# A change to a kernel

A Trainium2 kernel in raw Bass for eight cores. Each change is traced through the code before it is run; then its result is given, and at the end why.

## The inputs

From the reference program:

~~~python
D_MODEL = 1024
BATCH = 8
SEQ = 2048
DEPTH = 2
CTX_LEN = 256
GRID_W = 64
NORM_EPS = 1e-6
N_HEADS = 8
N_KV_HEADS = 2
HEAD_DIM = 64
Q_GROUP = N_HEADS // N_KV_HEADS
Q_WIDTH = N_HEADS * HEAD_DIM
KV_WIDTH = N_KV_HEADS * HEAD_DIM
ROPE_THETA = 10000.0
AXIS_PAIRS = HEAD_DIM // 4
Q_BLOCK = 128
SC_WIDTH = 256
FOURIER_GROUPS = 4
FOURIER_WIDTH = 256
FOURIER_GROUP = FOURIER_WIDTH // FOURIER_GROUPS
POOL_WINDOWS = (2, 4, 8, 16)
POOL_WIDTH = 256
POOL_GROUP = POOL_WIDTH // len(POOL_WINDOWS)
N_BRANCHES = 4
D_FF = 2816
OFF_Q = 0
OFF_K = OFF_Q + Q_WIDTH
OFF_V = OFF_K + KV_WIDTH
OFF_SC = OFF_V + KV_WIDTH
OFF_F = OFF_SC + 3 * SC_WIDTH
OFF_P = OFF_F + FOURIER_WIDTH
OFF_G = OFF_P + POOL_WIDTH
IN_WIDTH = OFF_G + N_BRANCHES * D_MODEL
def setup_inputs(seed: int = 0) -> dict:
    key = jax.random.key(seed)
    ks = jax.random.split(key, 24)
    f32 = jnp.float32
    def nrm(k, shape, scale):
        return jax.random.normal(k, shape, f32) * scale
    L, D = DEPTH, D_MODEL
    return {
        "x": nrm(ks[0], (BATCH, SEQ, D), 1.0),
        "c": nrm(ks[1], (BATCH, D), 1.0),
        "ctx": nrm(ks[2], (BATCH, CTX_LEN, D), 1.0),
        "c_ctx": nrm(ks[3], (D,), 1.0),
        "w_mod": nrm(ks[4], (L, D, 6 * D), 0.5 * D ** -0.5),
        "b_mod": nrm(ks[5], (L, 6 * D), 0.02),
        "norm1": 1.0 + nrm(ks[6], (L, D), 0.02),
        "norm2": 1.0 + nrm(ks[7], (L, D), 0.02),
        "w_in": nrm(ks[8], (L, D, IN_WIDTH), D ** -0.5),
        "conv_sc": nrm(ks[9], (L, 3, SC_WIDTH), 3 ** -0.5),
        "qk_gain": 1.0 + nrm(ks[10], (L, 2, HEAD_DIM), 0.02),
        "pool_mat": nrm(ks[11], (L, len(POOL_WINDOWS), POOL_GROUP, POOL_GROUP), POOL_GROUP ** -0.5),
        "pool_scale": 1.0 + nrm(ks[12], (L, POOL_WIDTH), 0.02),
        "w_br_attn": nrm(ks[13], (L, Q_WIDTH, D), Q_WIDTH ** -0.5),
        "w_br_sc": nrm(ks[14], (L, SC_WIDTH, D), SC_WIDTH ** -0.5),
        "w_br_f": nrm(ks[15], (L, FOURIER_WIDTH, D), FOURIER_WIDTH ** -0.5),
        "w_br_p": nrm(ks[16], (L, POOL_WIDTH, D), POOL_WIDTH ** -0.5),
        "w_out": nrm(ks[17], (L, D, D), D ** -0.5),
        "w_up": nrm(ks[18], (L, D, 2 * D_FF), D ** -0.5),
        "w_conv_ffn": nrm(ks[19], (L, 3, 2 * D_FF), 3 ** -0.5),
        "w_down": nrm(ks[20], (L, D_FF, D), D_FF ** -0.5),
        "final_norm": 1.0 + nrm(ks[21], (D,), 0.02),
    }
~~~

## The kernel

This version passes the check below. Parts that the changes do not touch are left out, as marked.

~~~python
import contextlib
import numpy as np
import ml_dtypes
import concourse.bass as bass
import concourse.mybir as mybir
from concourse.bass_utils import run_bass_kernel_spmd
F32 = mybir.dt.float32
BF16 = mybir.dt.bfloat16
AF = mybir.ActivationFunctionType
ALU = mybir.AluOpType
D = 1024
SEQ = 2048
CTX = 256
NT = SEQ + CTX
# ... lines 15 to 50 left out
def _win_cols():
    cols = []
# ... lines 53 to 56 left out
        for part in range(3):
# ... lines 58 to 73 left out
def _consts():
# ... lines 75 to 79 left out
        half = (p // 16) % 2
# ... lines 81 to 92 left out
    for wi, w in enumerate((2, 4, 8, 16)):
        left, right = (w - 1) // 2, w // 2
        lo = np.maximum(t - left, 0)
# ... lines 96 to 115 left out
    rope = np.stack([np.cos(ang), np.sin(ang)], axis=1)
    rope = rope.reshape(128, 2, 4, 512).transpose(2, 0, 1, 3)
    def dft(N, wj, ni):
        nn = np.arange(1, N // 2 + 1, dtype=np.int64)
        prod = (np.outer(nn, nn) % N).astype(np.float64) * (2 * np.pi / N)
        sc = 1.0 / np.sqrt(64.0 * N)
# ... lines 122 to 127 left out
def _prep_shared(inp):
    f = lambda a: np.asarray(a, dtype=np.float32)
    cols = _win_cols()
# ... lines 131 to 159 left out
    cb, rope, dftl, dftc = _consts()
# ... lines 161 to 166 left out
def _smalls(inp, b):
# ... lines 168 to 187 left out
        for ch in range(2):
            for g in range(2):
                bd[g * 64:(g + 1) * 64, l, ch, g * 64:(g + 1) * 64] = pm[l, 2 * ch + g]
# ... lines 191 to 197 stand in the diff
    return [0, 1, 2, 3, 4] if l < DEPTH - 1 else [1, 2, 3, 4]
def tile_at(i):
    return 0 if i < 2 else 1 + (i - 2) // 4
def subtiles(t):
    return range(0, 2) if t == 0 else range(2 + 4 * (t - 1), 6 + 4 * (t - 1))
FOLDED = (1, 8)
FOLD_SCALE = (1.0 / np.sqrt(64.0 * CTX), 1.0 / np.sqrt(64.0 * SEQ))
def fold_block(g, i):
    c0, n = (0, CTX) if g == 0 else (CTX, SEQ)
# ... lines 207 to 210 left out
def segments(l):
    return [(0, CTX), (CTX, SEQ)] if l < DEPTH - 1 else [(CTX, SEQ)]
# ... lines 213 to 216 left out
    for ci, (t, j) in enumerate(att_chunks(l)):
# ... lines 218 to 221 left out
def braid(main, fill):
    out, done = [], 0
    for n, step in enumerate(main):
        out.append(step)
        upto = -(-len(fill) * (n + 1) // len(main))
        out += fill[done:upto]
        done = upto
    return out if main else fill
def squares_of(l, which, t):
    steps = [("square", l, which, t, 0)]
# ... lines 232 to 236 left out
def norm_between(l, which, tiles, lag, ahead, after):
    rows = []
    for n in range(len(tiles) + lag):
# ... lines 240 to 243 left out
        for step in braid(braid(main, rows), fill):
            yield step
        rows = []
        if fill:
            yield ("norm", l, which, tiles[n - 1])
# ... lines 249 to 255 stand in the diff
    return [("none",)] + steps
def heads(l, which, names):
    steps = []
    for n, name in enumerate(names):
        steps.append(("head", l, which) + name)
        if n:
            steps.append(("turn", l, which) + names[n - 1])
    return steps + [("turn", l, which) + names[-1], ("close", l, which)]
def beginning(t):
    steps = [("x_in", t, k) for k in range(8)]
# ... lines 266 to 272 left out
def order():
# ... lines 274 to 276 left out
    for step in norm_between(0, 0, range(5), 3, beginning, lambda m: entry(0, m)):
        yield step
    for l in range(DEPTH):
        full = tiles_of(l)
        if l:
# ... lines 282 to 292 stand in the diff
        for blk in (6, 7):
# ... lines 294 to 302 stand in the diff
            for i in subtiles(t)[::2]:
                yield ("xp", l, i)
        for seg in ([0], [1, 2, 3, 4]) if 0 in full else ([1, 2, 3, 4],):
# ... lines 306 to 312 left out
        for step in heads(l, "q", [(j, t) for j in range(4) for t in full]):
            yield step
        pairs = att_pairs(l)
        left = [(0, blk) for blk in range(8, 24)] + [(1, blk) for blk in range(24)] if l == 0 else []
# ... lines 317 to 319 left out
        for pi, (ci, t, j, kt, first, last) in enumerate(pairs):
# ... lines 321 to 336 left out
        left = []
        for c in range(6):
            for n, t in enumerate(full):
# ... lines 340 to 345 left out
                left = outs(c // 3, t) if c % 3 == 2 else []
        for n in range(len(full) + 2):
# ... lines 348 to 352 left out
            if n > 1:
                left = outs(2, full[n - 2])
# ... lines 355 to 357 left out
            left = []
# ... lines 359 to 368 left out
        for step in rows_of(l, 1, full[-1]):
            yield step
        for step in ffn_order(l, full):
# ... lines 372 to 400 left out
class Line:
    def __init__(self, sem, step):
        self.sem = sem
        self.step = step
        self.count = 0
class Book:
    def __init__(self):
        self.events = {}
    def tick(self, line, *event):
        line.count += line.step
        self.events[event] = (line, line.count)
        return line.sem, line.step
    def at(self, *event):
        line, count = self.events.get(event, (None, 0))
        return (line.sem if line else None), count
class Ring:
# ... lines 417 to 425 left out
    def claim(self, key, *freed_by, slot=None):
        if slot is None:
            slot = self.taken % self.in_turn
            self.taken += 1
        before = self.freed[slot]
        self.freed[slot] = freed_by
        self.slots[key] = slot
        return slot, before
    def slot(self, key):
        return self.slots.get(key, 0)
# ... lines 436 to 439 left out
    def wait_ge(self, sem, count):
        if self.e is None or sem is None or count <= self.seen.get(sem.name, 0):
            return
        self.seen[sem.name] = count
        self.e.wait_ge(sem, count)
class Dry:
    def then_inc(self, sem, step):
        return self
# ... lines 448 to 453 left out
    def tensor_tensor(self, *a, **k):
        return self
    def tensor_scalar(self, *a, **k):
        return self
    def scalar_tensor_tensor(self, *a, **k):
        return self
# ... lines 460 to 467 left out
def build_nc():
    nc = bass.Bass("TRN2", target_bir_lowering=False, dynamic_dma_scratch_size=8192)
    def din(name, shape, dt=F32):
        return nc.dram_tensor(name, list(shape), dt, kind="ExternalInput").ap()
# ... lines 472 to 488 left out
    with es:
# ... lines 490 to 494 left out
        big = sb("big", [128, 8, NT], BF16)
        pbuf = sb("pbuf", [128, 2, NT], BF16)
# ... lines 497 to 512 left out
        tmp = sb("tmp", [128, 4, 512], F32)
# ... lines 514 to 521 left out
        banks = [ps[:, i, :] for i in range(8)]
        def semaphore(name):
            return es.enter_context(nc.semaphore(name))
        const_in = [Line(semaphore(f"const_in{i}"), 16) for i in range(4)]
        x_in = [Line(semaphore(f"x_in{i}"), 16) for i in range(2)]
# ... lines 527 to 532 left out
        psum_full = Line(semaphore("psum_full"), 1)
        act_wrote = Line(semaphore("act_wrote"), 1)
        dve_wrote = Line(semaphore("dve_wrote"), 1)
# ... lines 536 to 539 left out
        tick, at = book.tick, book.at
        bank = Ring(8, in_turn=6)
# ... lines 542 to 546 left out
        query_temps = Ring(4)
# ... lines 548 to 557 left out
        xcs = bigf[:, 0:9 * 512].rearrange("p (t k s c) -> p t k s c", t=9, k=2, s=2)
# ... lines 559 to 569 left out
        def cols(t):
            return slice(TILE_C0[t], TILE_C0[t] + TILE_W[t])
# ... lines 572 to 606 left out
        def head_ring(hn):
            return head_temps if hn[1] == "k" else query_temps
        def head_temp(part, hn):
            n = head_ring(hn).slot((part, hn))
            return tmp[:, n + 2 if hn[1] == "k" else n, 0:TILE_W[hn[3]]]
# ... lines 612 to 615 left out
        def column(name, i):
            o = _off[name][0] + i
            return smalls[:, o:o + 1]
        def mod_column(l, part, k, s):
            return modT[:, l, part * 8 + k, s:s + 1]
        def h_written(l, which, t):
            return ("h_out", l, which, t, 7)
        def tensor_program(e, w):
            def x_in_(g, k):
# ... lines 625 to 633 left out
                ins.then_inc(*tick(psum_full, "x_tr", g, k))
            def mod(l, blk, at_bank):
# ... lines 636 to 645 left out
                ins.then_inc(*tick(psum_full, "mod_mm", l, blk))
            norms = []
            def sq(l, which, t, k):
                key = ("norm", l, which, t)
                if k == 0:
                    norms.append(t)
                    b, before = bank.claim(key, ("h_t", l, which, t, 7), slot=NORM_BANKS[len(norms) % 2])
                    for ev in before:
                        w.wait_ge(*at(*ev))
                    w.wait_ge(*at("cb"))
# ... lines 656 to 663 stand in the diff
            def head(l, which, j, t):
                hn = (l, which, j, t)
                W = TILE_W[t]
                key, half = (("win", l, 0), 0) if which == "k" else (("win", l, 6 + j // 2), j % 2)
                w.wait_ge(*at(*key))
                w.wait_ge(*at(*h_written(l, 0, t)))
                b, before = bank.claim(("head", hn), ("head_sq", hn), ("head_y", hn))
# ... lines 671 to 688 stand in the diff
                             stop=True).then_inc(*tick(psum_full, "head_rot", hn))
# ... lines 690 to 701 stand in the diff
            def f(l, half, t):
                key = ("win", l, 1)
                w.wait_ge(*at(*key))
                b, before = bank.claim(("f", l, half, t), ("f_out", l, half, t))
                for ev in before:
                    w.wait_ge(*at(*ev))
                project(b, key, half, t).then_inc(*tick(psum_full, "f_mm", l, half, t))
            def xcs_(l, g, i):
                w.wait_ge(*at("partners", l, g, i))
                b, before = bank.claim(("xcs", l, g, i), ("xcs_out", l, g, i))
                for ev in before:
                    w.wait_ge(*at(*ev))
                there, _ = fold_block(g, i)
                for k in range(2):
                    o = k * 256
                    e.matmul(banks[b][:, o:o + 256], pbuf[:, k, there], bdcs, start=k == 0, stop=False)
                    e.matmul(banks[b][:, o:o + 128], partners[:, g + i, k, :], bdc, start=False, stop=False)
                    ins = e.matmul(banks[b][:, o + 128:o + 256], partners[:, g + i, k, :], nsin, start=False, stop=k == 1)
# ... lines 720 to 726 stand in the diff
                for k in range(2):
                    e.matmul(banks[b][:, k:k + 1], bdc, pbuf[:, k, c0:c0 + 1], start=True, stop=True)
                for k in range(2):
                    for i in range(FOLDED[g]):
                        ins = e.matmul(banks[b][:, 2 + k:3 + k], xcs[:, g + i, k, 0, :], ones[:, 0:1], start=i == 0,
                                       stop=i == FOLDED[g] - 1)
                ins.then_inc(*tick(psum_full, "dft0_mm", l, g))
            def dft(l, g, q, i):
                W = (128, 256)[g]
                if i == 0:
                    for k in range(2):
# ... lines 738 to 744 stand in the diff
                    n = i * 2 + ii
                    for k, b in enumerate(DFT_BANKS):
                        for s in range(2):
                            ins = e.matmul(banks[b][:, s * 256:s * 256 + W], xcs[:, g + n, k, s, :], m[:, ii, s, :],
                                           start=n == s == 0, stop=s == 1 and n == FOLDED[g] - 1)
                ins.then_inc(*tick(psum_full, "dft_mm", l, g, q, i))
            def sc(l, ci, t):
# ... lines 752 to 756 left out
                project(b, key, ci % 2, t).then_inc(*tick(psum_full, "sc_mm", l, ci, t))
            def xp_(l, i):
# ... lines 759 to 769 left out
                ins.then_inc(*tick(psum_full, "xp_mm", l, i))
            def band(l, ch, i0):
                lo, hi = seg_range(tile_at(i0))
# ... lines 773 to 787 left out
                ins.then_inc(*tick(psum_full, "band_mm", l, ch, i0))
            def pm(l, ch, t):
# ... lines 790 to 795 left out
                e.matmul(banks[b][:, 0:TILE_W[t]], bdpm[:, ch, :], big[:, 2 + ch, cols(t)], start=True,
                         stop=True).then_inc(*tick(psum_full, "pm_mm", l, ch, t))
            def scores(l, pi):
                ci, t, j, kt, first, last = att_pairs(l)[pi]
                w.wait_ge(*at("head_out", (l, "k", 0, tile_at(kt))))
                w.wait_ge(*at("head_out", (l, "q", j, t)))
                for hh in range(2):
# ... lines 803 to 806 left out
                    e.matmul(banks[b][:, 0:TILE_W[t]], KT[rows, kt * 128:kt * 128 + 128], big[rows, j, cols(t)],
                             start=True, stop=True).then_inc(*tick(psum_full, "S", l, pi, hh))
            def values(l, pi):
# ... lines 810 to 823 left out
                ins.then_inc(*tick(psum_full, "values", l, pi))
            def gate(l, c, t, i):
# ... lines 826 to 831 left out
                project(b, key, i % 2, t).then_inc(*tick(psum_full, "gate_mm", l, c, t, i))
                b, before = bank.claim(("branch", l, c, t, i), ("gated", l, c, t, i))
# ... lines 834 to 836 left out
                w.wait_ge(*at(*key))
                wb = wring[:, weights.slot(key), 0:1280].rearrange("p (k c) -> p k c", k=10)
                kks = (range(0, 4), range(4, 6), range(6, 8), range(8, 10))[i]
# ... lines 840 to 846 stand in the diff
                    w.wait_ge(*at("pm_out", l, 1, t))
                for kk in kks:
                    ins = e.matmul(banks[b][:, 0:W], wb[:, kk, :], branch_in(kk)[:, cols(t)], start=kk == kks[0],
                                   stop=kk == kks[-1])
                ins.then_inc(*tick(psum_full, "branch_mm", l, c, t, i))
            def out(l, h, t, d):
                W = TILE_W[t]
                cs = Y_GROUPS[h]
                b, before = bank.claim(("out", l, h, t, d), ("out_add", l, h, t, d))
                for ev in before:
                    w.wait_ge(*at(*ev))
                for c in cs:
                    w.wait_ge(*at("wout", l, c))
                    w.wait_ge(*at("yt", l, c, t))
                    ins = e.matmul(banks[b][:, 0:W], wout[:, c % 3, d * 128:d * 128 + 128], ysum[:, c % 3, cols(t)],
                                   start=c == cs[0], stop=c == cs[-1])
                ins.then_inc(*tick(psum_full, "out_mm", l, h, t, d))
# ... lines 864 to 874 stand in the diff
                for n in range(0, len(js), 2):
                    w.wait_ge(*at("wdn", l, g, n // 2 if g == NGRP - 1 else 0))
                w.wait_ge(*at("act_out", l, js[-1], t))
                b, before = bank.claim(("down", l, g, t, d), ("down_add", l, g, t, d))
                for ev in before:
                    w.wait_ge(*at(*ev))
                for n, j in enumerate(js):
                    ins = e.matmul(banks[b][:, 0:W], down_w(l, g, n)[:, d * 128:d * 128 + 128],
                                   act_chunk(j)[:, cols(t)], start=n == 0, stop=j == js[-1])
                ins.then_inc(*tick(psum_full, "down_mm", l, g, t, d))
            def fin(t, k):
# ... lines 886 to 894 left out
                ins.then_inc(*tick(psum_full, "fin_tr", t, k))
# ... lines 896 to 900 left out
        def scalar_program(e, w):
# ... lines 902 to 925 left out
            def norm(l, which, t):
# ... lines 927 to 933 left out
            def head(l, which, j, t):
# ... lines 935 to 948 left out
                e.activation(out=ytp[:, s, 0:W], in_=banks[bank.slot(("head", hn))][:, 0:W], func=AF.Identity,
                             scale=column("qkg", l * 2 + (which == "k"))).then_inc(*tick(act_wrote, "head_y", hn))
            def turn(l, which, j, t):
                hn = (l, which, j, t)
                r = banks[bank.slot(("head_ss", hn))][:, 0:TILE_W[t]]
                w.wait_ge(*at("head_ss", hn))
# ... lines 955 to 957 left out
            def v(l, t):
# ... lines 959 to 964 left out
                src = banks[bank.slot(("v", l, t))][:, 0:nt * 128].rearrange("p (t s c) -> p t s c", t=nt, s=2)
                e.activation(out=vt[:, :, 0:3:2, :], in_=src,
                             func=AF.Identity).then_inc(*tick(act_wrote, "v_out", l, t))
            def f(l, half, t):
# ... lines 969 to 971 left out
                e.activation(out=pbuf[:, half, cols(t)], in_=banks[bank.slot(("f", l, half, t))][:, 0:TILE_W[t]],
                             func=AF.Identity).then_inc(*tick(act_wrote, "f_out", l, half, t))
            def xcs_(l, g, i):
                w.wait_ge(*at("xcs_mm", l, g, i))
                dst = xcs[:, g + i, :, :, :].rearrange("p k s c -> p (k s c)")
                src = banks[bank.slot(("xcs", l, g, i))][:, :]
                if i < FOLDED[g] - 1:
                    e.activation(out=dst, in_=src, func=AF.Identity).then_inc(*tick(act_wrote, "xcs_out", l, g, i))
                else:
                    e.activation(out=dst, in_=src, func=AF.Identity,
                                 scale=column("half", 0)).then_inc(*tick(act_wrote, "xcs_out", l, g, i))
            def dft0(l, g):
# ... lines 984 to 988 left out
                c0 = (0, CTX)[g]
# ... lines 990 to 993 left out
            def dft(l, g, q, i):
# ... lines 995 to 1000 left out
                elif g and l == 0:
                    w.wait_ge(*at("dft_out", l, 0, 0, 1))
                for k in range(2):
                    e.activation(out=tf[:, k, 0:W], in_=banks[DFT_BANKS[k]][:, 0:W], func=AF.Identity,
                                 bias=fbias[:, g, k:k + 1]).then_inc(*tick(act_wrote, "dft_even", l, g, q, k))
            def sc(l, ci, t):
                if ci % 3 == 2:
# ... lines 1008 to 1014 stand in the diff
            def xp_(l, i):
                w.wait_ge(*at("xp_mm", l, i))
                e.activation(out=xp[:, i:i + 2, :].rearrange("p t c -> p (t c)"), in_=banks[bank.slot(("xp", l, i))][:, :],
                             func=AF.Identity).then_inc(*tick(act_wrote, "xp_out", l, i))
            def band(l, ch, i0):
                w.wait_ge(*at("band_mm", l, ch, i0))
                dst = big[:, 2 + ch, i0 * 128:i0 * 128 + 256].rearrange("p (j n) -> p j n", j=2)
                src = banks[bank.slot(("band", l, ch, i0))][:, :].rearrange("p (j g n) -> p j g n", j=2, g=2)
                e.activation(out=dst[0:64], in_=src[0:64, :, 0, :],
# ... lines 1024 to 1030 stand in the diff
            def values(l, pi):
                ci, t, j, kt, first, last = att_pairs(l)[pi]
                W = TILE_W[t]
                s, before = probs.claim((l, pi), ("values", l, pi))
                w.wait_ge(*at("head_sin", (l, "q", 3, 4)))
# ... lines 1036 to 1050 left out
            def up(l, j, t, half):
# ... lines 1052 to 1055 left out
                w.wait_ge(*at("up_mm", l, j, t, half))
# ... lines 1057 to 1060 left out
            def conv(l, j, t):
                if j is not None:
                    W = TILE_W[t]
                    if j:
# ... lines 1065 to 1067 left out
                        w.wait_ge(*at(*h_written(l, 1, 4)))
# ... lines 1069 to 1092 left out
        def vector_program(e, w):
            e.memset(epsc[:, :], EPS).then_inc(*tick(dve_wrote, "eps"))
            def mod(l, blk, at_bank):
# ... lines 1096 to 1099 left out
                e.tensor_scalar(modT[:, l, blk * 2 + 1, :], b[:, 2:4], column("bmod", l * 48 + blk * 2 + 1), None,
                                ALU.add).then_inc(*tick(dve_wrote, "mod_out", l, blk))
            def vecs_(l, half):
                w.wait_ge(*at("mod_out", l, 23 if half else 7))
                if l:
                    w.wait_ge(*at(*h_written(l - 1, half, 4)))
# ... lines 1106 to 1110 left out
                ins.then_inc(*tick(dve_wrote, "vecs", l, half))
            def scale(l, which, t, p):
# ... lines 1113 to 1119 left out
                elif l:
                    w.wait_ge(*at("up_mm", l - 1, NFF - 1, t, 1))
# ... lines 1122 to 1124 left out
                for k in (2 * p, 2 * p + 1):
# ... lines 1126 to 1128 left out
                    e.scalar_tensor_tensor(tf[:, n, 0:W], resid(t, k), vecs[:, s, which, k:k + 1], r, ALU.mult,
                                           ALU.mult).then_inc(*tick(dve_wrote, "h_t", l, which, t, k))
                    w.wait_ge(*at("h_t", l, which, t, k))
                    e.tensor_scalar(hT[:, k, cols(t)], tf[:, n, 0:W], mod_column(l, which * 3, k, s), None,
                                    ALU.add).then_inc(*tick(dve_wrote, "h_out", l, which, t, k))
            open_head = []
# ... lines 1135 to 1142 stand in the diff
                w.wait_ge(*at("head_y", hn))
                _, before = head_ring(hn).claim(("head", hn), ("head_out", hn))
                for ev in before:
                    w.wait_ge(*at(*ev))
                t1 = head_temp("head", hn)
                if t:
# ... lines 1149 to 1163 stand in the diff
                hn = open_head.pop()
                j, t = hn[2:]
                W = TILE_W[t]
                w.wait_ge(*at("head_sum" if t else "head_copy", hn))
                w.wait_ge(*at("head_rstd", hn))
                if which == "q":
                    w.wait_ge(*at("pm_mm", l, 1, 4))
                elif t > 2:
                    w.wait_ge(*at("sq_mm", l, 0, 4, 7))
                e.tensor_tensor(head_dst(l, which, j, t), head_temp("head", hn),
                                banks[bank.slot(("head_ss", hn))][:, 0:W],
                                ALU.mult).then_inc(*tick(dve_wrote, "head_out", hn))
            def dft(l, g, q, i):
# ... lines 1177 to 1179 left out
                c0, n = ((0, CTX), (CTX, SEQ))[g]
                a, b = c0 + 1 + W * q, c0 + n - 1 - W * q
                for k in range(2):
                    odd = banks[DFT_BANKS[k]][:, 256:256 + W]
                    w.wait_ge(*at("dft_even", l, g, q, k))
                    e.tensor_tensor(big[:, 6 + k, a:a + W], tf[:, k, 0:W], odd,
                                    ALU.add).then_inc(*tick(dve_wrote, "dft_front", l, g, q, k))
                    w.wait_ge(*at("dft_front", l, g, q, k))
                    e.tensor_tensor(big[:, 6 + k, b:b - W:-1], tf[:, k, 0:W], odd,
                                    ALU.subtract).then_inc(*tick(dve_wrote, "dft_out", l, g, q, k))
            def sc(l, ci, t):
                if ci % 3 < 2:
                    return
                w.wait_ge(*at("sc_mm", l, ci, t))
# ... lines 1194 to 1218 stand in the diff
                src = banks[bank.slot(("band", l, ch, i0))][:, :].rearrange("p (j g n) -> p j g n", j=2, g=2)
                e.tensor_copy(dst[64:128], src[64:128, :, 1, :]).then_inc(*tick(dve_wrote, "band_hi", l, ch, i0))
# ... lines 1221 to 1226 stand in the diff
                w.wait_ge(*at("values", l, att_pairs(l).index((ci, t, j, 1, False, True))))
                lo, hi = slice(0, 64), slice(64, 128)
                b0, b1 = (banks[b] for b in O_BANKS[ci % 2])
                e.tensor_copy(tf[lo, m, 0:W], b0[hi, 0:W]).then_inc(*tick(dve_wrote, "den", l, ci, 0))
                e.tensor_copy(tf[hi, m, 0:W], b1[lo, 0:W]).then_inc(*tick(dve_wrote, "den", l, ci, 1))
                w.wait_ge(*at("den", l, ci, 1))
                e.reciprocal(tf[:, m, 0:W], tf[:, m, 0:W]).then_inc(*tick(dve_wrote, "den_inv", l, ci))
                w.wait_ge(*at("den_inv", l, ci))
                e.tensor_tensor(big[lo, j, cols(t)], b0[lo, 0:W], tf[lo, m, 0:W],
                                ALU.mult).then_inc(*tick(dve_wrote, "attended", l, ci, 0))
                e.tensor_tensor(big[hi, j, cols(t)], b1[hi, 0:W], tf[hi, m, 0:W],
                                ALU.mult).then_inc(*tick(dve_wrote, "attended", l, ci, 1))
            def gate(l, c, t, i):
# ... lines 1240 to 1245 left out
                if i == 0:
                    n, before = accs.claim((l, c, t), ("yt", l, c, t))
                    dst = rs[:, n, 0:W]
                else:
                    n, before = temps.claim(("gate", key), ("y_add", *key) if i < 3 else ("yt", l, c, t))
                    dst = tf[:, n, 0:W]
                for ev in before:
                    w.wait_ge(*at(*ev))
                e.tensor_tensor(dst, b[:, 0:W], g, ALU.mult).then_inc(*tick(dve_wrote, "gated", *key))
            def out(l, h, t, d):
# ... lines 1256 to 1261 left out
                e.scalar_tensor_tensor(r, banks[bank.slot(("out", l, h, t, d))][:, 0:W],
                                       mod_column(l, 2, d, int(t == 0)), r, ALU.mult,
                                       ALU.add).then_inc(*tick(dve_wrote, "out_add", l, h, t, d))
            act_left = []
            def conv(l, j, t):
                if j is not None:
                    W, c0 = TILE_W[t], TILE_C0[t]
                    left = int(t > 1)
                    right = int(0 < t < 4)
                    for half in range(2):
# ... lines 1272 to 1275 left out
                        e.scalar_tensor_tensor(c[:, 1 - left:W], u[:, c0 - left:c0 + W - 1] if left else u[:, c0:c0 + W - 1],
                                               column("wcf", o), c[:, 1 - left:W], ALU.mult,
                                               ALU.add).then_inc(*tick(dve_wrote, "conv_1", l, j, t, half))
                        w.wait_ge(*at("conv_1", l, j, t, half))
# ... lines 1280 to 1282 left out
                        e.scalar_tensor_tensor(c[:, 0:W - 1 + right], u[:, c0 + 1:c0 + W + right],
                                               column("wcf", o + 2), c[:, 0:W - 1 + right], ALU.mult,
                                               ALU.add).then_inc(*tick(dve_wrote, what, l, j, t))
                if act_left:
# ... lines 1287 to 1294 left out
                    e.tensor_tensor(act_chunk(kj)[:, cols(kt)], conv_tile(key, 0), conv_tile(key, 1),
                                    ALU.mult).then_inc(*tick(dve_wrote, "act_out", *key))
                if j is not None:
                    act_left.append((l, j, t))
            def down(l, g, t, d):
# ... lines 1300 to 1303 left out
                e.scalar_tensor_tensor(r, banks[bank.slot(("down", l, g, t, d))][:, 0:W],
                                       mod_column(l, 5, d, int(t == 0)), r, ALU.mult,
                                       ALU.add).then_inc(*tick(dve_wrote, "down_add", l, g, t, d))
            def fin(t, k):
# ... lines 1308 to 1312 left out
                e.scalar_tensor_tensor(tf[:, n, :], resid(t, k), column("fnorm", k),
                                       banks[bank.slot(("norm", DEPTH - 1, 2, t))][:, :], ALU.mult,
                                       ALU.mult).then_inc(*tick(dve_wrote, "h_t", DEPTH - 1, 2, t, k))
# ... lines 1316 to 1320 left out
        def pool_program(e, w):
            def load(key, dst_of, src):
# ... lines 1323 to 1325 left out
                e.dma_start(out=dst_of(wring[:, s, :]), in_=src).then_inc(*tick(weights_in[s], *key))
# ... lines 1327 to 1346 left out
            def head(l, which, j, t):
                hn = (l, which, j, t)
                W = TILE_W[t]
                if which == "k" and t == 0:
# ... lines 1351 to 1353 left out
                        w.wait_ge(*at("down_mm", l - 1, NGRP - 2, 4, 7))
                    e.memset(Vt[:, :, 64:128], 1.0).then_inc(*tick(pool_wrote, "v_ones", l))
                    e.dma_start(out=bdpm[:, :, :].rearrange("p a b -> p (a b)"),
# ... lines 1357 to 1370 stand in the diff
                win(l, blk)
            def fetch(l, c):
                win(l, 8 + 2 * c)
                win(l, 9 + 2 * c)
                load(("wbr", l, c), lambda dst: dst[:, 0:1280], wbr_d[l, c].rearrange("p k c -> p (k c)"))
# ... lines 1376 to 1390 left out
            def gate(l, c, t, i):
                W = TILE_W[t]
                key = (l, c, t, i)
                if i:
                    acc = rs[:, accs.slot((l, c, t)), 0:W]
                    part = tf[:, temps.slot(("gate", key)), 0:W]
                    w.wait_ge(*at("gated", *key))
                    if i < 3:
                        if i == 2:
                            w.wait_ge(*at("y_add", l, c, t, 1))
                        e.tensor_tensor(acc, acc, part, ALU.add).then_inc(*tick(pool_wrote, "y_add", *key))
                    else:
# ... lines 1403 to 1405 left out
                        e.tensor_tensor(ysum[:, c % 3, cols(t)], acc, part,
                                        ALU.add).then_inc(*tick(pool_wrote, "yt", l, c, t))
            def up(l, j, t, half):
# ... lines 1409 to 1413 left out
                if j == GROUPS[g][-1] and g < NGRP - 1:
# ... lines 1415 to 1418 left out
                    if g == 1:
                        w.wait_ge(*at("up_mm", l, 0, 4, 1))
# ... lines 1421 to 1437 left out
        def sync_program(e, w):
            e.dma_start(out=identf[:, :], in_=identf_d[:, :]).then_inc(*tick(const_in[2], "identf"))
            e.dma_start(out=smalls[:, :], in_=smalls_d[:, :]).then_inc(*tick(const_in[1], "smalls"))
            def x_load(g):
                n = 2 if g == 0 else 4
                src = ctx_d if g == 0 else x_d[(g - 1) * 512:g * 512, :]
                if g > 1:
                    w.wait_ge(*at("x_tr", g - 2, 7))
                e.dma_start(out=x_stage(g)[:, 0:n, :],
                            in_=src.rearrange("(t p) d -> p t d", p=128)).then_inc(*tick(x_in[g % 2], "x", g))
# ... lines 1448 to 1454 left out
            def turn(l, which, j, t):
                hn = (l, which, j, t)
                if t:
# ... lines 1458 to 1460 left out
                    e.dma_start(out=table(("rope", hn)), in_=rope_d[t - 1]).then_inc(*tick(line, "rope", hn))
            def dft(l, g, q, i):
                key = ("dft", l, g, q, i)
                line = claim_table(key, ("dft_mm", l, g, q, i))
                src = dftl_d[q, i] if g else dftc_d
                e.dma_start(out=fold_table(key), in_=src).then_inc(*tick(line, *key))
# ... lines 1467 to 1489 left out
        with nc.Block() as block:
            @block.sync
            def _(e):
                sync_program(e, Waiter(e))
            @block.tensor
            def _(e):
                tensor_program(e, Waiter(e))
            @block.scalar
            def _(e):
                scalar_program(e, Waiter(e))
            @block.vector
            def _(e):
                vector_program(e, Waiter(e))
            @block.gpsimd
            def _(e):
# ... lines 1505 to 1521 left out
~~~

## The check

Each version is built for the chip and then run in the instruction-level simulator with its race detector on. The run must end, and the outputs must be finite and agree with the reference within bounds. A version can fail by a data race, a semaphore race, a deadlock, NaN or inf, wrong values, a read of memory that it has not written, or a refusal by the build. The simulator fills memory that was never written with NaN and refuses most reads of bytes that still belong to an earlier tile.

## Change 1, to the kernel above

~~~diff
--- before.py
+++ after.py
@@ -191,7 +191,7 @@
     return s, np.ascontiguousarray(bd.reshape(128, DEPTH * 256))
 TILE_C0 = [0, 256, 768, 1280, 1792]
 TILE_W = [256, 512, 512, 512, 512]
-NORM_BANKS = DFT_BANKS = (6, 7)
+NORM_BANKS = DFT_BANKS = HEAD_BANKS = (6, 7)
 Q_BANKS = ((0, 1), (2, 3))
 O_BANKS = ((4, 5), (6, 7))
 def tiles_of(l):
@@ -249,7 +249,12 @@
             rows = rows_of(l, which, tiles[n - 1])
 def entry(l, m):
     steps = [("v", l, m)] + ([("f", l, half, m) for half in range(2)] if m in tiles_of(l) else [])
-    return steps + key_heads(l)[2 * m - 2:2 * m] if m else steps
+    if m == 3:
+        blocks = [(l, 0, 0)] * (0 in tiles_of(l)) + [(l, 1, i) for i in range(4, 8)]
+        steps += [("backward",) + b for b in blocks] + key_heads(l)[4:6] + [("xcs",) + b for b in blocks]
+    elif m:
+        steps += key_heads(l)[2 * m - 2:2 * m]
+    return steps
 def key_heads(l):
     names = [(0, t) for t in range(5)]
     steps = heads(l, "k", names)
@@ -282,11 +287,10 @@
             for blk in range(2, 6):
                 yield ("fetch_in", l, blk)
         segs = (0, 1) if 0 in full else (1,)
-        blocks = [(l, g, i) for g in segs for i in range(FOLDED[g])]
-        turned = [("backward",) + b for b in blocks]
-        for step in turned[:3]:
-            yield step
-        for step in braid(braid([("xcs",) + b for b in blocks], turned[3:]), key_heads(l)[8:]):
+        blocks = [(l, 1, i) for i in range(4)]
+        for b in blocks:
+            yield ("backward",) + b
+        for step in braid([("xcs",) + b for b in blocks], key_heads(l)[8:]):
             yield step
         for g in segs:
             yield ("dft0", l, g)
@@ -294,9 +298,12 @@
             yield ("fetch_in", l, blk)
         short = []
         for ci in range(6):
-            short += [("sc", l, ci, t) for t in full]
+            for t in full:
+                short.append(("sc", l, ci, t))
+                if ci % 3 == 2 and t != 1:
+                    short.append(("sc_conv", l, ci // 3, max(t - 1, 0)))
             if ci % 3 == 2:
-                short.append(("sc_conv", l, ci // 3))
+                short.append(("sc_conv", l, ci // 3, 4))
         for step in braid(short, [("dft", l, g, q, i) for g in segs for q in range((1, 4)[g]) for i in range((1, 4)[g])]):
             yield step
         for t in full:
@@ -656,8 +663,10 @@
                 w.wait_ge(*at("sq", l, which, t, k))
                 e.matmul(banks[bank.slot(key)][:, 0:TILE_W[t]], ones, square(l, which, t, k), start=k == 0,
                          stop=k == 7).then_inc(*tick(psum_full, "sq_mm", l, which, t, k))
-            def project(b, key, half, t):
+            def project(b, key, half, t, norm=None):
                 for k in range(8):
+                    if norm:
+                        w.wait_ge(*at("h_out", *norm, t, k))
                     ins = e.matmul(banks[b][:, 0:TILE_W[t]], weight_cols(key, half)[:, k, :], hT[:, k, cols(t)],
                                    start=k == 0, stop=k == 7)
                 return ins
@@ -671,18 +680,24 @@
                 for ev in before:
                     w.wait_ge(*at(*ev))
                 project(b, key, half, t).then_inc(*tick(psum_full, "head_mm", hn))
+            queries = []
             def turn(l, which, j, t):
                 hn = (l, which, j, t)
                 W = TILE_W[t]
                 w.wait_ge(*at("head_sq", hn))
-                b, before = bank.claim(("head_ss", hn), ("head_out", hn))
+                if which == "q":
+                    queries.append(hn)
+                    own = HEAD_BANKS[len(queries) % 2]
+                else:
+                    own = None
+                b, before = bank.claim(("head_ss", hn), ("head_out", hn), slot=own)
                 for ev in before:
                     w.wait_ge(*at(*ev))
                 e.matmul(banks[b][:, 0:W], bones, tb[:, squares.slot(("head", hn)), 0:W], start=True,
                          stop=True).then_inc(*tick(psum_full, "head_ss", hn))
                 if t:
                     w.wait_ge(*at("head_y", hn))
-                    b, before = bank.claim(("head_rot", hn), ("head_sin", hn))
+                    b, before = bank.claim(("head_rot", hn), ("head_sin" if which == "q" else "head_sum", hn))
                     for ev in before:
                         w.wait_ge(*at(*ev))
                     e.matmul(banks[b][:, 0:W], rot, ytp[:, ys.slot(hn), 0:W], start=True,
@@ -690,12 +705,13 @@
             def v(l, t):
                 key = ("win", l, 0)
                 w.wait_ge(*at(*key))
-                w.wait_ge(*at(*h_written(l, 0, t)))
                 b, before = bank.claim(("v", l, t), ("v_out", l, t))
                 for ev in before:
                     w.wait_ge(*at(*ev))
                 for n, i in enumerate(subtiles(t)):
                     for k in range(8):
+                        if n == 0:
+                            w.wait_ge(*at("h_out", l, 0, t, k))
                         ins = e.matmul(banks[b][:, n * 128:n * 128 + 128], hT[:, k, i * 128:i * 128 + 128],
                                        weight_cols(key, 1)[:, k, :], start=k == 0, stop=k == 7)
                 ins.then_inc(*tick(psum_full, "v_mm", l, t))
@@ -720,7 +736,7 @@
                 ins.then_inc(*tick(psum_full, "xcs_mm", l, g, i))
             def dft0(l, g):
                 c0 = (0, CTX)[g]
-                w.wait_ge(*at("xcs_out", l, g, FOLDED[g] - 1))
+                w.wait_ge(*at("xcs_out", l, g, 3 * g))
                 b, before = bank.claim(("dft0", l, g), ("dft0_out", l, g, 1))
                 for ev in before:
                     w.wait_ge(*at(*ev))
@@ -738,7 +754,7 @@
                         b, before = bank.claim(("dft", l, g, q, k), ("dft_out", l, g, q, k), slot=DFT_BANKS[k])
                         for ev in before:
                             w.wait_ge(*at(*ev))
-                w.wait_ge(*at("xcs_out", l, g, FOLDED[g] - 1))
+                w.wait_ge(*at("xcs_out", l, g, 3 * g))
                 w.wait_ge(*at("dft", l, g, q, i))
                 m = fold_table(("dft", l, g, q, i))
                 for ii in range(1 + g):
@@ -840,7 +856,7 @@
                 if i == 0:
                     w.wait_ge(*at("attended", l, att_chunks(l).index((t, 3)), 1))
                 if i == 1:
-                    w.wait_ge(*at("sc_done", l, 1))
+                    w.wait_ge(*at("sc_done", l, 1, 4))
                 if i == 2:
                     w.wait_ge(*at("dft_out", l, 1 if t else 0, 3 if t else 0, 1))
                 if i == 3:
@@ -864,11 +880,10 @@
             def up(l, j, t, half):
                 key = ("wup", l, j)
                 w.wait_ge(*at(*key))
-                w.wait_ge(*at(*h_written(l, 1, t)))
                 b, before = bank.claim(("up", l, j, t, half), ("up_out", l, j, t, half))
                 for ev in before:
                     w.wait_ge(*at(*ev))
-                project(b, key, half, t).then_inc(*tick(psum_full, "up_mm", l, j, t, half))
+                project(b, key, half, t, None if j or half else (l, 1)).then_inc(*tick(psum_full, "up_mm", l, j, t, half))
             def down(l, g, t, d):
                 W = TILE_W[t]
                 js = GROUPS[g]
@@ -1008,7 +1023,7 @@
                     return
                 w.wait_ge(*at("sc_mm", l, ci, t))
                 if ci == 4:
-                    w.wait_ge(*at("sc_done", l, 0))
+                    w.wait_ge(*at("sc_done", l, 0, t))
                 dst = big[:, 4 + ci // 3, cols(t)] if ci % 3 == 0 else pbuf[:, 1, cols(t)]
                 e.activation(out=dst, in_=banks[bank.slot(("sc", l, ci, t))][:, 0:TILE_W[t]],
                              func=AF.Identity).then_inc(*tick(act_wrote, "sc_out", l, ci, t))
@@ -1024,7 +1039,7 @@
                              func=AF.Identity).then_inc(*tick(act_wrote, "band_lo", l, ch, i0))
             def pm(l, ch, t):
                 w.wait_ge(*at("pm_mm", l, ch, t))
-                w.wait_ge(*at("sc_done", l, 1))
+                w.wait_ge(*at("sc_done", l, 1, 4))
                 e.activation(out=pbuf[:, ch, cols(t)], in_=banks[bank.slot(("pm", l, ch, t))][:, 0:TILE_W[t]],
                              func=AF.Identity,
                              scale=column("pscale", l * 2 + ch)).then_inc(*tick(act_wrote, "pm_out", l, ch, t))
@@ -1135,8 +1150,8 @@
             def turn(l, which, j, t):
                 hn = (l, which, j, t)
                 W = TILE_W[t]
-                close(l, which)
-                open_head.append(hn)
+                if which == "k":
+                    close(l, which)
                 y = ytp[:, ys.slot(hn), 0:W]
                 if l:
                     w.wait_ge(*at("act_out", l - 1, NFF - 1, 4))
@@ -1149,15 +1164,25 @@
                     rope = table(("rope", hn))
                     w.wait_ge(*at("rope", hn))
                     e.tensor_tensor(t1, y, rope[:, 0, 0:W], ALU.mult).then_inc(*tick(dve_wrote, "head_cos", hn))
-                    _, before = head_ring(hn).claim(("head_sin", hn), ("head_sum", hn))
-                    for ev in before:
-                        w.wait_ge(*at(*ev))
+                    b = banks[bank.slot(("head_rot", hn))]
+                    if which == "k":
+                        part = b[:, 0:W]
+                    else:
+                        _, before = query_temps.claim(("head_sin", hn), ("head_sum", hn))
+                        for ev in before:
+                            w.wait_ge(*at(*ev))
+                        part = head_temp("head_sin", hn)
                     w.wait_ge(*at("head_rot", hn))
-                    b = banks[bank.slot(("head_rot", hn))]
-                    e.tensor_tensor(head_temp("head_sin", hn), b[:, 0:W], rope[:, 1, 0:W],
+                    e.tensor_tensor(part, b[:, 0:W], rope[:, 1, 0:W],
                                     ALU.mult).then_inc(*tick(dve_wrote, "head_sin", hn))
+                    if which == "k":
+                        w.wait_ge(*at("head_sin", hn))
+                        e.tensor_tensor(t1, t1, part, ALU.add).then_inc(*tick(dve_wrote, "head_sum", hn))
                 else:
                     e.tensor_copy(t1, y).then_inc(*tick(dve_wrote, "head_copy", hn))
+                if which == "q":
+                    close(l, which)
+                open_head.append(hn)
             def close(l, which):
                 if not open_head:
                     return
@@ -1194,25 +1219,26 @@
                 w.wait_ge(*at("sc_out", l, ci - 1, t))
                 e.tensor_tensor(pbuf[:, 0, cols(t)], banks[bank.slot(("sc", l, ci, t))][:, 0:TILE_W[t]],
                                 pbuf[:, 1, cols(t)], ALU.mult).then_inc(*tick(dve_wrote, "sc_out", l, ci, t))
-            def sc_conv(l, j):
-                lo = segments(l)[0][0]
-                w.wait_ge(*at("sc_out", l, 3 * j + 2, 4))
-                for c0, n in segments(l):
-                    conv3(pbuf[:, 1, c0:c0 + n], pbuf[:, 0, c0:c0 + n], "convsc", (l * 2 + j) * 3, ("sc", l, j, c0))
-                w.wait_ge(*at("conv_2", ("sc", l, j, CTX)))
-                w.wait_ge(*at("sc_out", l, 3 * j, 4))
-                e.tensor_tensor(big[:, 4 + j, lo:NT], big[:, 4 + j, lo:NT], pbuf[:, 1, lo:NT],
-                                ALU.mult).then_inc(*tick(dve_wrote, "sc_done", l, j))
-            def conv3(dst, src, name, o, key):
-                n = src.shape[-1]
-                e.tensor_scalar(dst, src, column(name, o + 1), None,
-                                ALU.mult).then_inc(*tick(dve_wrote, "conv_0", key))
-                w.wait_ge(*at("conv_0", key))
-                e.scalar_tensor_tensor(dst[:, 1:n], src[:, 0:n - 1], column(name, o), dst[:, 1:n], ALU.mult,
-                                       ALU.add).then_inc(*tick(dve_wrote, "conv_1", key))
-                w.wait_ge(*at("conv_1", key))
-                return e.scalar_tensor_tensor(dst[:, 0:n - 1], src[:, 1:n], column(name, o + 2), dst[:, 0:n - 1],
-                                              ALU.mult, ALU.add).then_inc(*tick(dve_wrote, "conv_2", key))
+            def sc_conv(l, j, t):
+                W, c0 = TILE_W[t], TILE_C0[t]
+                left, right = int(t > 1), int(0 < t < 4)
+                key, o = (l, j, t), (l * 2 + j) * 3
+                x, c = pbuf[:, 0, :], pbuf[:, 1, cols(t)]
+                w.wait_ge(*at("sc_out", l, 3 * j + 2, t + right))
+                e.tensor_scalar(c, x[:, c0:c0 + W], column("convsc", o + 1), None,
+                                ALU.mult).then_inc(*tick(dve_wrote, "conv_0", *key))
+                w.wait_ge(*at("conv_0", *key))
+                e.scalar_tensor_tensor(c[:, 1 - left:W], x[:, c0 - left:c0 + W - 1] if left else x[:, c0:c0 + W - 1],
+                                       column("convsc", o), c[:, 1 - left:W], ALU.mult,
+                                       ALU.add).then_inc(*tick(dve_wrote, "conv_1", *key))
+                w.wait_ge(*at("conv_1", *key))
+                e.scalar_tensor_tensor(c[:, 0:W - 1 + right], x[:, c0 + 1:c0 + W + right], column("convsc", o + 2),
+                                       c[:, 0:W - 1 + right], ALU.mult,
+                                       ALU.add).then_inc(*tick(dve_wrote, "conv_2", *key))
+                w.wait_ge(*at("conv_2", *key))
+                w.wait_ge(*at("sc_out", l, 3 * j, t))
+                e.tensor_tensor(big[:, 4 + j, cols(t)], big[:, 4 + j, cols(t)], c,
+                                ALU.mult).then_inc(*tick(dve_wrote, "sc_done", l, j, t))
             def band(l, ch, i0):
                 w.wait_ge(*at("band_lo", l, ch, i0))
                 dst = big[:, 2 + ch, i0 * 128:i0 * 128 + 256].rearrange("p (j n) -> p j n", j=2)
@@ -1221,6 +1247,8 @@
             def attend(l, ci):
                 t, j = att_chunks(l)[ci]
                 W = TILE_W[t]
+                if ci == 0:
+                    w.wait_ge(*at("head_out", (l, "q", 3, 4)))
                 m, before = temps.claim((l, ci), ("attended", l, ci, 1))
                 for ev in before:
                     w.wait_ge(*at(*ev))
@@ -1357,14 +1385,13 @@
                                 in_=bdpm_d[:, l * 256:l * 256 + 256]).then_inc(*tick(const_in[3], "bdpm", l))
             def turn(l, which, j, t):
                 hn = (l, which, j, t)
-                W = TILE_W[t]
-                if t:
+                if t and which == "q":
                     w.wait_ge(*at("head_sin", hn))
                     t1 = head_temp("head", hn)
                     e.tensor_tensor(t1, t1, head_temp("head_sin", hn),
                                     ALU.add).then_inc(*tick(pool_wrote, "head_sum", hn))
             def backward(l, g, i):
-                w.wait_ge(*at("f_out", l, 1, 4))
+                w.wait_ge(*at("f_out", l, 1, (4 if i < 4 else 3) if g else 0))
                 _, back = fold_block(g, i)
                 e.tensor_copy(partners[:, g + i, :, :], pbuf[:, :, back]).then_inc(*tick(pool_wrote, "partners", l, g, i))
             def fetch_in(l, blk):
~~~

### Trace

1. Hunks in order.
   - `HEAD_BANKS` = (6, 7).
   - `entry` at m = 3 adds `backward`/`xcs` for g0 i0 and g1 i4..7 around `key_heads[4:6]`; the later block list shrinks to g1 i0..3.
   - `sc_conv` becomes per tile.
   - `project` gets per-k `h_out` waits. Query `head_ss` goes to bank 6 or 7; key `head_rot` is freed by `head_sum`.
   - `v` waits per k. `dft0`/`dft` wait for `xcs_out` 3*g.
   - Gate, `sc`, `pm` use the new `sc_done` keys. `up` passes a norm.
   - Vector `turn`: keys work in place in PSUM; for queries `close` moves to the end. `sc_conv` is rewritten and `attend` gets a wait.
   - Pool `turn` serves queries only; `backward` waits per tile.

2. Do the folded blocks at m = 3 read only written columns of `pbuf`? The body of `fold_block` is left out, but the dft writes (`a = c0+1+W*q`, `b = c0+n-1-W*q`) give the fold. For g = 1, i = 4: there 769..896, back 1791..1664. For i = 7: there 1153..1280, back 1407..1280. Column 1280 belongs to tile 3 (1280..1791), so all lie in tiles 2 and 3. `backward` waits `f_out(l,1,3)`; half 0 precedes half 1 on ScalarE, which the Trainium skill describes as strict FIFO. For i = 0..3, back is 2303..1792 in tile 4, waiting for tile 4. For g = 0, tile 0. The index line `(4 if i < 4 else 3) if g else 0` matches all three.

3. Are all nine blocks still made once? l = 0: (0,0), 1:4..7, then 1:0..3. l = 1: no context block, and `segs` is (1,). The last one issued for g = 1 is i = 3 and for g = 0 is i = 0, hence `3 * g`. Earlier blocks have lower `act_wrote` counts, so waiting for the last covers them. The half scale stays on i = 7.

4. `xcs` is `bigf[:, 0:9*512]`, 4608 elements, the size of two rows of `big` if `bigf` is its flat view (the definition is left out). Could an early xcs write at l = 1 hit bytes that layer 0's `down` still reads? Scalar `xcs_` waits `xcs_mm`, and matmuls complete in program order. Entry(m) is yielded with n = m + lag. Lag 1 would put `v(m)` beside the squares of the same tile, before the `norm` yielded at the end of that trip, so lag must be at least 2. Entry 3 is then at n >= 5, after `ahead` of tile 4 at n = 4. Downs of tile 4 precede `xcs_mm`. At l = 0 the transposes of tile 4 are likewise earlier (lag 3).

5. Might the squares of tile 4 share these bytes? `elif t > 2: w.wait_ge(*at("sq_mm", l, 0, 4, 7))` before the key `head_out` suggests that they sit with the key tiles instead. The placement itself is left out.

6. `key_heads` slices: none, head0 | head1, turn0 | head2, turn1 | head3, turn2 | head4, turn3, turn4, close. m = 3 takes [4:6], as before.

7. Keys in PSUM. `tensor_tensor(part, b, rope)` has one PSUM input and an fp32 PSUM output, which the Trainium skill allows VectorE for 4-byte writes. The next op reads `t1` from SBUF and `part` from PSUM, again one PSUM input, after waiting `head_sin`; that count also covers `head_cos`. PE reuses the bank only after `head_sum`, now ticked on `dve_wrote`. Pool skips keys, so no second tick of that event exists, and `close` finds `head_sum` on the new line.

8. Queries: does late `close` starve a ring? `query_temps` has 4 slots. l = 0: t0 takes 0; t1 takes 1, 2; t2 takes 3, 0, where 0 needs `head_out(t0)`, issued at the end of turn t1. t3 takes 1 (`head_out(t1)`, end of turn t2) and 2. The next j's t0 takes 1, freed by t3, closed in turn t4. A reuse is always at least two heads back, already closed. With l = 1, pairs 0,1 and 2,3 alternate with the same result.

9. Banks 6/7: query 1 takes 7, query 2 takes 6, query 3 takes 7 after `head_out` of query 1, which Vector issues at the end of turn 2. Turn 2 needs only its own `head_rot`, issued on PE before turn 3. There is no cycle. The first claim inherits `dft_out` from the ring. Query 20 ends in bank 6, which `O_BANKS[1]` reuses; the claim in `values` is left out, so that handover rests on the ring alone.

10. `open_head`: a query turn closes the previous head, then appends its own; keys close first. The final `close` step empties it. Exactly one entry is ever held.

11. `sc_conv` order for l = 0: t0 -> conv 0, t1 -> none, t2 -> 1, t3 -> 2, t4 -> 3, then 4. l = 1: t2 -> 1, and so on. Halos: t = 1 has left 0, right 1, widths W-1 and W; t = 2 has W and W; t = 4 has W and W-1; t = 0 has both W-1. Each conv waits `sc_out(t + right)`, so the right neighbour column is written. `conv_0` overwrites `pbuf[:,1,cols(t)]` only after `sc_out`, whose instruction read it, completed.

12. Second round: ScalarE writes `pbuf[:,1,cols(t)]` after `sc_done(l,0,t)`, the last reader of that slice. Does `sc(5,3)` overwrite column 1791 while conv(0,4) reads it? Conv(0,4) has `w.wait_ge(*at("conv_2", *key))` on Vector's own queue before its final multiply, so its reads are complete before `sc(5,3)` can issue.

13. Event names: `("conv_2", l, j, t)` would collide with FFN's `(what, l, j, t)` if `what` were "conv_2"; its lines are left out. It must distinguish halves, since the key lacks `half`. FFN `conv_1` carries `half`, so that one differs from the new key.

14. Does `sc_done` with the old key survive? Gate, `sc` and `pm` are all updated to (l, 1, 4) or (l, 0, t). `at` gives no wait for a missing event, but no old key is printed.

15. Per-k waits: `v` at n = 0 waits each `h_out` before its matmul; later subtiles and `f` follow on PE. `up` waits only at j = 0, half 0, which should be the first use of each tile; the body of `ffn_order` is left out. `attend` waits for the last `head_out`, already issued earlier on Vector, so it cannot hang.

16. No printed line yields a fault. The riskiest new access is the early xcs write into `xcs`, closed by `w.wait_ge(*at("xcs_mm", l, g, i))` and PE order; the residual doubts are the event name in step 13 and the bank 6 handover. The forecast is that the version passes.

Verdict before the run: it passes the check (chance of passing: 80 in 100).

### Result

The version passed the check. It also gave the right result on a Trainium2 chip.

## Why change 1 passed

A near version failed with a data race:

~~~text
RaceCondition: Single-core race (core 0)
WRITE(tmp) without proper synchronization with prior op READ(tmp) which is DVE instruction #260, but this WRITE is only synchronized with DVE instructions through #259.
Prior Instruction I-24265 : DVE TensorTensor out=[dt.bfloat16@big_set+8192:[[18432, 128], [1, 512]]] in=[dt.float32@tmp_set:[[2048, 128], [1, 512]], dt.float32@ps_set+3584:[[4096, 128], [1, 512]]] op=AluOpType.mult  update:S[dve_wrote]++1
Current Instruction I-24270 : DVE TensorCopy out=[dt.float32@tmp_set:[[2048, 64], [1, 256]]] in=[dt.float32@ps_set+264192:[[4096, 64], [1, 256]]]  update:S[dve_wrote]++1
~~~

From that version to this one:

~~~diff
--- before.py
+++ after.py
@@ -1248,4 +1248,6 @@
                 t, j = att_chunks(l)[ci]
                 W = TILE_W[t]
+                if ci == 0:
+                    w.wait_ge(*at("head_out", (l, "q", 3, 4)))
                 m, before = temps.claim((l, ci), ("attended", l, ci, 1))
                 for ev in before:
~~~

Moving `close(l, which)` to the end of a query `turn` makes the multiply that ticks `head_out` for head (0, q, 3, 3) issue after `head_sin` of head (0, q, 3, 4). That multiply reads `tmp` slot 0: claims 32 and 33 of the four-slot ring take slots 0 and 1. The first `attend` of layer 0 copies 64 partitions of 256 columns into that slot.

The near version's message names this pair. I-24265 writes `big` at offset 8192 = 3*2304 + 1280, which is j = 3, tile 3, from bank 7 (3584 = 7*512). I-24270 reads bank 4, partitions 64 to 127. "Synchronized … through #259" fits the last `close`: it waits for Pool's `head_sum`, which itself waited only for `head_sin` of (3, 4). ScalarE's `values` waits for the same `head_sin`, so the wait for `values` in `attend` reaches no further. The multiply is #260.

In the kernel before the change `close` came first in `turn`, so that multiply preceded `head_sin` of (3, 4), and the same Pool chain covered it. `w.wait_ge(*at("head_out", (l, "q", 3, 4)))` at `ci == 0` restores the order, since its count is later than #260's on the same line. The rule comes from the message: issue order on the Vector queue does not order a read against a later write. `temps` and `query_temps` are separate rings over one buffer, so no claim adds the wait.

The trace in hindsight. The forecast was right, but the trace did not reach what decides the case. Step 15 met the new `attend` wait and asked only whether it can hang, never what it orders. Step 8 followed reuse inside `query_temps` alone, not into `temps`.

Step 16 is false in "The riskiest new access is the early xcs write": the pair that decides is the moved `head_out` multiply and the `attend` copy into `tmp` slot 0, which is not itself a new access. Step 10 is false in "Exactly one entry is ever held": `open_head` holds none before the first turn and after the last `close`. Step 9 is too narrow in "Turn 2 needs only its own `head_rot`": that turn also waits for `head_y` and the rope table, and its `close` for `head_rstd` of query 1. The other recounted numbers hold.

Steps 2, 4, 5, 9, 13 and 15 rested partly on left-out lines. The pass shows no reported fault from the `conv_2` name or the bank 6 handover.

To carry over. When a change moves a buffer's last read later on the same engine queue, look for a later writer that reaches those bytes through another ring, and check that its waits reach the moved read's own count rather than an earlier one.
